# A change to a kernel

A Trainium2 kernel in Tile for eight cores. Each change is traced through the code before it is run; then its result is given, and at the end why.

## The inputs

From the reference program:

~~~python
D_MODEL = 1024
BATCH = 1
SEQ = 1024
DEPTH = 1
ATTN_HEADS = 8
ATTN_HEAD_DIM = 64
ATTN_V_DIM = 2 * ATTN_HEAD_DIM
ATTN_WIDTH = ATTN_HEADS * 2 * ATTN_HEAD_DIM
Q_BLOCK = 128
CONV_WIDTH = 512
CONV_K = 3
POOL_WINDOWS = (2, 4, 8, 16)
POOL_GROUP = 128
POOL_WIDTH = POOL_GROUP * len(POOL_WINDOWS)
N_BRANCH = 3
D_FF = -(-8 * D_MODEL // (3 * 256)) * 256
EPS = 1e-6
OFF_Q = 0
OFF_K = OFF_Q + ATTN_WIDTH
OFF_V = OFF_K + ATTN_WIDTH
OFF_CB = OFF_V + ATTN_WIDTH
OFF_CC = OFF_CB + CONV_WIDTH
OFF_CH = OFF_CC + CONV_WIDTH
OFF_POOL = OFF_CH + CONV_WIDTH
OFF_GATE = OFF_POOL + POOL_WIDTH
IN_COLS = OFF_GATE + N_BRANCH * D_MODEL
kernel_name = "hybrid_diffattn_conv_pool_gated"
_drawn_inputs = setup_float32
def setup_float32(seed: int = 0) -> dict:
    key = jax.random.key(0)
    ks = jax.random.split(key, 24)
    f32 = jnp.float32
    nrm = lambda k, shape, fan_in: jax.random.normal(k, shape, f32) * fan_in ** -0.5
    gain = lambda k, shape: 1.0 + 0.02 * jax.random.normal(k, shape, f32)
    L, D = DEPTH, D_MODEL
    return {
        "x": jax.random.normal(ks[0], (BATCH, SEQ, D), f32),
        "g_pre_mix": gain(ks[1], (L, D)),
        "w_in": nrm(ks[2], (L, D, IN_COLS), D),
        "b_gate": 0.02 * jax.random.normal(ks[3], (L, N_BRANCH * D), f32),
        "lambda_q1": 0.1 * jax.random.normal(ks[4], (L, ATTN_HEAD_DIM), f32),
        "lambda_k1": 0.1 * jax.random.normal(ks[5], (L, ATTN_HEAD_DIM), f32),
        "lambda_q2": 0.1 * jax.random.normal(ks[6], (L, ATTN_HEAD_DIM), f32),
        "lambda_k2": 0.1 * jax.random.normal(ks[7], (L, ATTN_HEAD_DIM), f32),
        "subln_g": gain(ks[8], (L, ATTN_V_DIM)),
        "w_attn_proj": nrm(ks[9], (L, ATTN_WIDTH, D), ATTN_WIDTH),
        "conv_w": nrm(ks[10], (L, CONV_K, CONV_WIDTH), CONV_K),
        "w_conv_proj": nrm(ks[11], (L, CONV_WIDTH, D), CONV_WIDTH),
        "pool_w": nrm(ks[12], (L, len(POOL_WINDOWS), POOL_GROUP, POOL_GROUP), POOL_GROUP),
        "pool_scale": 1.0 + 0.1 * jax.random.normal(ks[13], (L, POOL_WIDTH), f32),
        "w_pool_proj": nrm(ks[14], (L, POOL_WIDTH, D), POOL_WIDTH),
        "w_out": nrm(ks[15], (L, D, D), D),
        "g_post_mix": gain(ks[16], (L, D)),
        "g_pre_ffn": gain(ks[17], (L, D)),
        "w_gate_up": nrm(ks[18], (L, D, 2 * D_FF), D),
        "w_down": nrm(ks[19], (L, D_FF, D), D_FF),
        "g_post_ffn": gain(ks[20], (L, D)),
    }
def setup_float32(seed=0):
    import zlib
    import numpy as np
    out = dict(_drawn_inputs(seed))
    spreads = {}
    factors = {'b_gate': 8.0,
     'lambda_k1': 4.161,
     'lambda_q2': 4.429,
     'subln_g': 6.254,
     'g_post_mix': 3.472,
     'g_pre_ffn': 3.462,
     'g_post_ffn': 18.538,
     'pool_scale': 2.692}
    for name, (base, spread) in spreads.items():
        noise = np.random.default_rng([zlib.crc32(name.encode()), seed]).standard_normal(out[name].shape)
        drawn = base * np.exp(spread * noise) if base else spread * noise
        out[name] = __import__('jax').numpy.asarray(drawn.astype(out[name].dtype))
    for name, factor in factors.items():
        out[name] = (out[name] * factor).astype(out[name].dtype)
    return out
def setup_inputs():
    return {k: jnp.asarray(v).astype(jnp.bfloat16) for k, v in setup_float32(0).items()}
~~~

## The kernel

This version passes the check below.

~~~python
import numpy as np
from concourse import mybir
import concourse.bass as bass
from concourse.libnrt import PhysicalAddress, get_dma_mask_from_physical, logical_to_physical_core_id
BF = mybir.dt.bfloat16
F32 = mybir.dt.float32
AF = mybir.ActivationFunctionType
ALU = mybir.AluOpType
AX = mybir.AxisListType
ET = mybir.EngineType
G8 = [list(range(8))]
EPS = 1e-6
NEG = -30000.0
OFF_Q, OFF_K, OFF_V = 0, 1024, 2048
OFF_CB, OFF_CC, OFF_CH, OFF_POOL, OFF_GATE = 3072, 3584, 4096, 4608, 5120
DFF = 2816
KB = 1024
PIECES = ((0, 384), (384, 256), (640, 256), (896, 128))
def input_shard_spec():
    return {}
def _bands():
    bf = mybir.dt.np(BF)
    t = np.zeros((8, 128, 8, 128), np.float64)
    a = np.arange(128)
    dist = a[None, :] - a[:, None]
    for r in range(8):
        w = 2 ** (r // 2 + 1)
        t[r, :, 0] = dist == 1
        t[r, :, 1] = dist == 2
        t[r, :, 2] = dist + 128 == 1
        t[r, :, 3] = dist + 128 == 2
        t[r, :, 4] = ((dist >= 0) & (dist < w)) / w - (dist == 0)
        t[r, :, 5] = (dist + 128 < w) / w
        first = ((dist >= 0) & (dist < w)) / np.minimum(a + 1, w)[None, :] - (dist == 0)
        t[r, :, 6] = first.astype(bf).astype(np.float64)
        t[r, :, 7] = first - t[r, :, 6]
    return t.astype(bf)
def kernel(tc, ins, outs):
    nc = tc.nc
    out = outs[0]
    sync, act, dve, pool, pe = nc.sync, nc.scalar, nc.vector, nc.gpsimd, nc.tensor
    btab = nc.inline_tensor(_bands(), name="band_table")
    w_in = ins["w_in"][0]
    x_in = ins["x"][0]
    pid = sync.partition_id()
    with (
        tc.sbuf_pool(name="big", bufs=1) as big,
        tc.sbuf_pool(name="mix", bufs=1) as mix,
        tc.sbuf_pool(name="con", bufs=1) as con,
        tc.sbuf_pool(name="tmp", bufs=2) as tmp,
        tc.psum_pool(name="ps", bufs=1) as psp,
        tc.manual_schedule(),
    ):
        def bt(shape, dt, name, off):
            return big.tile(shape, dt, name=name, offset=off)
        def mt(shape, dt, name, off, **kw):
            return mix.tile(shape, dt, name=name, offset=off, **kw)
        def ps1(shape=(128, 512), dt=F32):
            return psp.tile(list(shape), dt, name="b1", tag="b1", bufs=4)
        def pso(dt=F32):
            return ps1((128, 128), dt)[:]
        def ps2():
            return psp.tile([128, 1024], F32, name="b2", tag="b2", bufs=2)
        xsh = [bt([128, 4, 1024], BF, f"xs{h}", 8 * h * KB) for h in range(2)]
        xs = lambda i: xsh[i // 4][:, i % 4, :]
        xT = bt([128, 8, 1024], BF, "xT", 16 * KB)
        wi = bt([128, 8, 1024], BF, "wi", 32 * KB)
        wap = bt([128, 8, 1024], BF, "wap", 48 * KB)
        wcp = bt([128, 4, 1024], BF, "wcp", 64 * KB)
        wpp = bt([128, 4, 1024], BF, "wpp", 72 * KB)
        wo = bt([128, 8, 1024], BF, "wo", 80 * KB)
        guf = [bt([128, 8, 2, 512], BF, f"gu{b}", (96 + 16 * b) * KB) for b in range(3)]
        T = 144
        def ld_x(i):
            sync.dma_start(out=xs(i), in_=x_in[i * 128:(i + 1) * 128, :])
        def ld_w(dst0, n, src0, mul):
            sync.dma_start(
                out=wi[:, :, dst0:dst0 + n],
                in_=w_in[:, bass.ds(pid * mul + src0, n)].rearrange("(k p) n -> p k n", p=128),
            )
        quad = con.tile([128, 128], F32, name="quad")
        rows = con.tile([32, 128], BF, name="rows")
        R_GPRE, R_GFFN, R_PSC, R_BG, R_SUB, R_LAM = 0, 8, 16, 20, 23, 24
        pool.memset(rows[:], 0.0)
        ident = con.tile([128, 128], BF, name="ident")
        maskn = con.tile([128, 128], BF, name="maskn")
        pool.memset(ident[:], 0.0)
        pool.affine_select(out=ident[:], in_=ident[:], compare_op=ALU.not_equal, fill=1.0,
                           base=0, pattern=[[-1, 128]], channel_multiplier=1)
        ones = con.tile([128, 128], F32, name="ones")
        pool.memset(ones[:], 1.0)
        pool.memset(maskn[:], 0.0)
        pool.affine_select(out=maskn[:], in_=maskn[:], compare_op=ALU.is_ge, fill=NEG,
                           base=0, pattern=[[-1, 128]], channel_multiplier=1)
        mhalf = con.tile([128, 1], F32, name="mhalf")
        pool.memset(mhalf[:], -0.5)
        epst = con.tile([128, 1], F32, name="epst")
        pool.memset(epst[:], EPS)
        pool.memset(quad[:], 0.0)
        for k in range(-3, 4):
            pool.affine_select(out=quad[:], in_=quad[:], compare_op=ALU.not_equal, fill=1.0,
                               base=32 * k, pattern=[[-1, 128]], channel_multiplier=1)
        def row(r, src, n=1, w=128):
            sync.dma_start(out=rows[r:r + n, 0:w], in_=src)
        vec = lambda nm: ins[nm][0].rearrange("(c p) -> c p", p=128)
        ld_x(0)
        row(R_GPRE, vec("g_pre_mix"), 8)
        for i in range(1, 4):
            ld_x(i)
        ld_w(0, 128, OFF_Q, 128)
        ld_w(128, 128, OFF_K, 128)
        row(R_SUB, ins["subln_g"][0:1, :])
        row(R_BG, ins["b_gate"][0][bass.ds(pid * 384, 384)].rearrange("(c p) -> c p", p=128), 3)
        ld_w(256, 128, OFF_V, 128)
        row(R_LAM, ins["lambda_q1"][0:1, :], 1, 64)
        row(R_LAM + 1, ins["lambda_k1"][0:1, :], 1, 64)
        ld_x(4)
        row(R_LAM + 2, ins["lambda_q2"][0:1, :], 1, 64)
        row(R_LAM + 3, ins["lambda_k2"][0:1, :], 1, 64)
        ld_x(5)
        row(R_PSC, vec("pool_scale"), 4)
        row(R_GFFN, vec("g_pre_ffn"), 8)
        ld_x(6)
        ld_x(7)
        ld_w(384, 64, OFF_CB, 64)
        ld_w(448, 64, OFF_POOL, 64)
        ld_w(512, 64, OFF_CC, 64)
        ld_w(576, 64, OFF_CH, 64)
        cwb = con.tile([128, 3, 64], BF, name="cwb")
        sync.dma_start(out=cwb[:], in_=ins["conv_w"][0:1, :, bass.ds(pid * 64, 64)].to_broadcast([128, 3, 64]))
        ld_w(640, 384, OFF_GATE, 384)
        bands = mt([128, 8, 128], BF, "bands", 23 * KB)
        sync.dma_start(out=bands[:], in_=btab[bass.ds(pid, 1), :, :, :].rearrange("o p a b -> (o p) a b"))
        xown = con.tile([128, 1024], BF, name="xown")
        gpm = con.tile([128, 1024], BF, name="gpm")
        gpf = con.tile([128, 256], BF, name="gpf")
        poolw = mt([128, 4, 128], BF, "poolw", 25 * KB)
        sync.dma_start(out=xown[:], in_=x_in[bass.ds(pid * 128, 128), :])
        sync.dma_start(out=poolw[:], in_=ins["pool_w"][0].rearrange("g c d -> c g d"))
        sync.dma_start(out=wcp[:], in_=ins["w_conv_proj"][0].rearrange("(k p) n -> p k n", p=128))
        sync.dma_start(out=wpp[:], in_=ins["w_pool_proj"][0].rearrange("(k p) n -> p k n", p=128))
        for nm_, t_ in (("w_attn_proj", wap), ("w_out", wo)):
            for hf_ in range(2):
                sync.dma_start(out=t_[:, hf_ * 4:(hf_ + 1) * 4, :],
                               in_=ins[nm_][0][hf_ * 512:(hf_ + 1) * 512, :].rearrange("(k p) n -> p k n", p=128))
        sync.dma_start(out=gpm[:], in_=ins["g_post_mix"][0:1, :].to_broadcast([128, 1024]))
        for q in range(4):
            sync.dma_start(out=gpf[q * 32:(q + 1) * 32, :], in_=ins["g_post_ffn"][0:1, q * 256:(q + 1) * 256].to_broadcast([32, 256]))
        wgu = ins["w_gate_up"][0]
        def ld_gu(t, b):
            n = min(512, DFF - b * 512)
            for u in range(2):
                sync.dma_start(out=t[:, :, u, :n],
                               in_=wgu[:, u * DFF + b * 512:u * DFF + b * 512 + n].rearrange("(k p) n -> p k n", p=128))
        for b in range(3):
            ld_gu(guf[b], b)
        def rstd_of(dst, ss):
            pool.tensor_scalar(out=dst, in0=ss, scalar1=EPS, scalar2=None, op0=ALU.add)
            pool.tensor_tensor(out=dst, in0=dst, in1=mhalf[:].to_broadcast(list(dst.shape)), op=ALU.pow)
        cols = con.tile([128, 32], F32, name="cols")
        gpre = cols[:, R_GPRE:R_GPRE + 8]
        gffn = cols[:, R_GFFN:R_GFFN + 8]
        psc = cols[:, R_PSC:R_PSC + 4]
        bgh = con.tile([128, 3], F32, name="bgh")
        subs = con.tile([128, 1], F32, name="subs")
        nlam = con.tile([128, 1], F32, name="nlam")
        gprec = con.tile([128, 8], F32, name="gprec")
        def warm(cnt, one=False):
            p = ps1() if one else ps2()
            for n in range(cnt):
                pe.matmul(p[:, 0:128], ident[:], maskn[:], start=True, stop=True)
        def small_g():
            p = psp.tile([128, 2048], BF, name="b2", tag="b2", bufs=2)
            pe.transpose(p[:, 0:8], rows[0:8, :], ident[0:8, 0:8])
            dve.tensor_copy(out=gprec[:], in_=p[:, 0:8])
        lp = con.tile([64, 2], F32, name="lp")
        def small_rest():
            p = ps1((128, 32), BF)
            pe.transpose(p[:], rows[:], ident[0:32, 0:32])
            dve.tensor_copy(out=cols[:], in_=p[:])
            for j in range(2):
                pool.tensor_tensor(out=lp[:, j:j + 1], in0=cols[0:64, R_LAM + 2 * j:R_LAM + 2 * j + 1],
                                   in1=cols[0:64, R_LAM + 2 * j + 1:R_LAM + 2 * j + 2], op=ALU.mult)
        def small_lam():
            p = ps1((128, 2))
            pe.matmul(p[:], ones[0:64, :], lp[:], start=True, stop=True)
            lexp = con.tile([128, 2], F32, name="lexp")
            act.activation(out=lexp[:], in_=p[:], func=AF.Exp)
            dve.scalar_tensor_tensor(out=nlam[:], in0=lexp[:, 1:2], scalar=-0.2, in1=lexp[:, 0:1], op0=ALU.add, op1=ALU.subtract)
            dve.tensor_scalar(out=subs[:], in0=cols[:, R_SUB:R_SUB + 1], scalar1=0.8, scalar2=None, op0=ALU.mult)
            dve.tensor_scalar(out=bgh[:], in0=cols[:, R_BG:R_BG + 3], scalar1=0.5, scalar2=None, op0=ALU.mult)
        xss = con.tile([128, 8], F32, name="xss")
        xr = con.tile([128, 8], F32, name="xr")
        Rb = bt([128, 512], F32, "Rb", 4 * KB)
        dg = bt([128, 4, 128], F32, "dg", 6 * KB)
        def junk_of(eng, w=1024):
            n = "ja" if eng is act else "jd"
            return tmp.tile([128, 1024], BF, name=n, tag=n, bufs=1)[:, :w]
        def sq(i, eng):
            junk = junk_of(eng)
            if eng is act:
                act.activation(out=junk, in_=xs(i), func=AF.Square, scale=1.0 / 32, accum_out=xss[:, i:i + 1])
            else:
                dve.scalar_tensor_tensor(out=junk, in0=xs(i), scalar=1.0 / 1024, in1=xs(i),
                                         op0=ALU.mult, op1=ALU.mult, accum_out=xss[:, i:i + 1])
        def rs4(h):
            s = slice(4 * h, 4 * h + 4)
            rstd_of(xr[:, s], xss[:, s])
        def xfirst():
            pts = [ps1((128, 1024), BF) for _ in range(4)]
            for i in range(4):
                for c in range(8):
                    pe.transpose(pts[c // 2][:, (c % 2) * 512 + i * 128:(c % 2) * 512 + (i + 1) * 128], xs(i)[:, c * 128:(c + 1) * 128], ident[:])
                sq(i, dve if i % 2 else act)
            rs4(0)
            for c in (0, 4, 1, 5, 2, 6, 3, 7):
                src = pts[c // 2][:, (c % 2) * 512:(c % 2) * 512 + 512]
                if c < 4:
                    dve.tensor_scalar(out=xT[:, c, 0:512], in0=src, scalar1=gprec[:, c:c + 1], scalar2=None, op0=ALU.mult)
                else:
                    act.activation(out=xT[:, c, 0:512], in_=src, func=AF.Copy, scale=gprec[:, c:c + 1])
        def rmm():
            for i in range(4):
                dve.tensor_scalar(out=dg[:, i, :], in0=ident[:], scalar1=xr[:, i:i + 1], scalar2=None, op0=ALU.mult)
            p = ps1()
            for i in range(4):
                pe.matmul(p[:, i * 128:(i + 1) * 128], ones[:], dg[:, i, :], start=True, stop=True)
            act.copy(out=Rb[:], in_=p[:])
        def xnorm1():
            rs4(1)
        def xscale1():
            for i in range(4, 8):
                dve.tensor_scalar(out=xs(i), in0=xs(i), scalar1=xr[:, i:i + 1], scalar2=None, op0=ALU.mult)
        def xtrans1(c0, c1):
            for c in range(c0, c1, 2):
                pt = ps1((128, 1024), BF)
                for cc_ in range(2):
                    for j in range(4):
                        pe.transpose(pt[:, (4 * cc_ + j) * 128:(4 * cc_ + j + 1) * 128], xsh[1][:, j, (c + cc_) * 128:(c + cc_ + 1) * 128], ident[:])
                for cc_ in range(2):
                    d = xT[:, c + cc_, 512:1024]
                    sr = pt[:, cc_ * 512:(cc_ + 1) * 512]
                    if c % 4 == 0:
                        dve.tensor_scalar(out=d, in0=sr, scalar1=gprec[:, c + cc_:c + cc_ + 1], scalar2=None, op0=ALU.mult)
                    else:
                        act.activation(out=d, in_=sr, func=AF.Copy, scale=gprec[:, c + cc_:c + cc_ + 1])
        qT = bt([128, 1024], BF, "qT", (T + 0) * KB)
        kT = bt([128, 1024], BF, "kT", (T + 2) * KB)
        V = bt([128, 8, 128], BF, "V", (T + 4) * KB)
        def proj_T(col, h):
            p = ps1()
            for n, k in enumerate((0, 4, 1, 5, 2, 6, 3, 7)):
                pe.matmul(p[:], wi[:, k, col:col + 128], xT[:, k, h * 512:(h + 1) * 512], start=(n == 0), stop=(n == 7))
            return p
        def qk(h, col, dst):
            p = proj_T(col, h)
            d = dst[:, h * 512:(h + 1) * 512]
            if h == 0:
                return lambda: dve.scalar_tensor_tensor(out=d, in0=p[:], scalar=1.0 if col else 0.125, in1=Rb[:], op0=ALU.mult, op1=ALU.mult)
            if col:
                dve.tensor_copy(out=d, in_=p[:])
            else:
                act.activation(out=d, in_=p[:], func=AF.Copy, scale=0.125)
        def v_(h):
            p = ps1()
            for j in range(4):
                s = 4 * h + j
                for k in range(8):
                    pe.matmul(p[:, j * 128:(j + 1) * 128], xT[:, k, s * 128:(s + 1) * 128], wi[:, k, 256:384],
                              start=(k == 0), stop=(k == 7))
            if h:
                act.copy(out=V[:, 4:8, :], in_=p[:].rearrange("p (a b) -> p a b", a=4))
            else:
                for j in range(4):
                    act.activation(out=V[:, j, :], in_=p[:, j * 128:(j + 1) * 128], func=AF.Copy, scale=xr[:, j:j + 1])
        GP = bt([128, 8, 128], BF, "GP", 0)
        Uc = bt([128, 8, 64], F32, "Uc", 2 * KB)
        UW = bt([128, 3, 8, 64], BF, "UW", 8 * KB)
        cps = bt([128, 8, 128], BF, "cps", 11 * KB)
        def cp(h, b):
            p = ps1()
            for j in range(2):
                s = 4 * h + 2 * b + j
                for k in range(8):
                    pe.matmul(p[:, j * 256:(j + 1) * 256], xT[:, k, s * 128:(s + 1) * 128], wi[:, k, 384:640],
                              start=(k == 0), stop=(k == 7))
            hc = tmp.tile([128, 2, 64], F32, name="hc")
            s0 = 4 * h + 2 * b
            pv = p[:].rearrange("p (a b) -> p a b", a=2)
            if h:
                act.copy(out=GP[:, s0:s0 + 2, :], in_=pv[:, :, 0:128])
                act.copy(out=hc[:], in_=pv[:, :, 192:256])
                dve.tensor_tensor(out=Uc[:, s0:s0 + 2, :], in0=pv[:, :, 128:192], in1=hc[:], op=ALU.mult)
            else:
                for j in range(2):
                    r = xr[:, s0 + j:s0 + j + 1]
                    act.activation(out=GP[:, s0 + j, :], in_=pv[:, j, 0:128], func=AF.Copy, scale=r)
                    act.activation(out=hc[:, j, :], in_=pv[:, j, 192:256], func=AF.Copy, scale=r)
                for j in range(2):
                    r = xr[:, s0 + j:s0 + j + 1]
                    dve.scalar_tensor_tensor(out=Uc[:, s0 + j, :], in0=pv[:, j, 128:192], scalar=r, in1=hc[:, j, :],
                                             op0=ALU.mult, op1=ALU.mult)
        def taps():
            for j in range(3):
                pool.tensor_tensor(out=UW[:, j], in0=Uc[:], in1=cwb[:, j:j + 1, :].to_broadcast([128, 8, 64]), op=ALU.mult)
        def convpool():
            f = lambda t: t.rearrange("p a b -> p (a b)")
            p = ps1()
            pe.matmul(p[:], ident[:], f(UW[:, 2]), start=True, stop=False)
            pe.matmul(p[:], bands[:, 0, :], f(UW[:, 1]), start=False, stop=False)
            pe.matmul(p[:], bands[:, 1, :], f(UW[:, 0]), start=False, stop=False)
            pe.matmul(p[:, 64:], bands[:, 2, :], f(UW[:, 1, 0:7]), start=False, stop=False)
            pe.matmul(p[:, 64:], bands[:, 3, :], f(UW[:, 0, 0:7]), start=False, stop=True)
            dve.tensor_tensor(out=cps[:, :, 0:64], in0=p[:].rearrange("p (a b) -> p a b", a=8), in1=GP[:, :, 0:64], op=ALU.mult)
            p = ps1()
            pe.matmul(p[:, 0:64], bands[:, 6, :], GP[:, 0, 64:128], start=True, stop=False)
            pe.matmul(p[:, 0:64], bands[:, 7, :], GP[:, 0, 64:128], start=False, stop=True)
            p3 = p[:].rearrange("p (a b) -> p a b", a=8)
            pe.matmul(p3[:, 1:8, :], bands[:, 4, :], GP[:, 1:8, 64:128], start=True, stop=False)
            pe.matmul(p3[:, 1:8, :], bands[:, 5, :], GP[:, 0:7, 64:128], start=False, stop=True)
            act.copy(out=cps[:, :, 64:128], in_=p3)
        ats = bt([128, 8, 128], BF, "ats", (T + 14) * KB)
        atr = mt([128, 8, 128], BF, "atr", 13 * KB)
        cpr = mt([128, 2, 512], BF, "cpr", 15 * KB)
        gts = mt([128, 3, 8, 128], BF, "gts", 0)
        gtr = mt([128, 24, 128], BF, "gtr", 17 * KB)
        def gate(h, g):
            p = proj_T(640 + g * 128, h)
            t = tmp.tile([128, 512], F32, name="gt", tag="f32s", bufs=2)
            if h == 0:
                dve.tensor_tensor(out=t[:], in0=p[:], in1=Rb[:], op=ALU.mult)
            act.activation(out=t[:], in_=p[:] if h else t[:], func=AF.Tanh, scale=0.5, bias=bgh[:, g:g + 1])
            fins.append(lambda: dve.tensor_scalar(out=gts[:, g, 4 * h:4 * h + 4, :].rearrange("p a b -> p (a b)"), in0=t[:],
                                                  scalar1=0.5, scalar2=0.5, op0=ALU.mult, op1=ALU.add))
        fins = []
        def fin():
            for f in fins:
                f()
            fins.clear()
        st_ = {}
        def S(i):
            W = (i + 1) * 128
            if i < 4:
                s = ps2()
                sc = [s[:, 0:W], s[:, 512:512 + W]]
            else:
                sc = [ps2()[:, 0:W] for _ in range(2)]
            for c in range(2):
                for n0 in range(0, W, 512):
                    n = min(512, W - n0)
                    pe.matmul(sc[c][:, n0:n0 + n], qT[c * 64:(c + 1) * 64, i * 128:W], kT[c * 64:(c + 1) * 64, n0:n0 + n],
                              start=True, stop=(n0 + n < W))
            for c in range(2):
                pe.matmul(sc[c][:, i * 128:W], ident[:], maskn[:], start=False, stop=True)
            nm = tmp.tile([128, 2], F32, name="nm")
            ll = tmp.tile([128, 2], F32, name="ll")
            if i < 4:
                dve.tensor_reduce(out=nm[:], in_=s[:].rearrange("p (c w) -> p c w", c=2)[:, :, 0:W], axis=AX.X, op=ALU.max, negate=True)
            Ps = []
            for c in range(2):
                if i >= 4:
                    dve.tensor_reduce(out=nm[:, c:c + 1], in_=sc[c], axis=AX.X, op=ALU.max, negate=True)
                P = big.tile([128, 1024], BF, name=f"P{c}", tag=f"P{c}", offset=(T + 6 + 4 * c) * KB, bufs=2)
                act.activation(out=P[:, :W], in_=sc[c], func=AF.Exp, bias=nm[:, c:c + 1], accum_out=ll[:, c:c + 1])
                Ps.append(P)
            st_[i] = (Ps, ll)
        def DD(i):
            Ps, ll = st_[i]
            W = (i + 1) * 128
            rr = tmp.tile([128, 1], F32, name="rr")
            dve.reciprocal(out=rr[:], in_=ll[:, 1:2])
            cf = tmp.tile([128, 1], F32, name="cf")
            dve.tensor_scalar(out=cf[:], in0=ll[:, 0:1], scalar1=rr[:], scalar2=nlam[:], op0=ALU.mult, op1=ALU.mult)
            dve.scalar_tensor_tensor(out=Ps[0][:, :W], in0=Ps[1][:, :W], scalar=cf[:], in1=Ps[0][:, :W], op0=ALU.mult, op1=ALU.add)
            le = tmp.tile([128, 1], F32, name="le", tag="le", bufs=4)
            pool.tensor_scalar(out=le[:], in0=ll[:, 0:1], scalar1=ll[:, 0:1], scalar2=EPS, op0=ALU.mult, op1=ALU.mult)
            st_[i] = (Ps[0], le)
        def PT(i):
            Pd, le = st_[i]
            PTt = mix.tile([128, 8, 128], BF, name="PT", tag="PT", offset=6 * KB, bufs=2)
            st_[i] = (PTt, le)
            p = ps1((128, 1024), BF)
            for j in range(i + 1):
                pe.transpose(p[:, j * 128:(j + 1) * 128], Pd[:, j * 128:(j + 1) * 128], ident[:])
            d = PTt[:].rearrange("p a b -> p (a b)")
            W = (i + 1) * 128
            if i in (2, 4, 5):
                act.copy(out=d[:, :W], in_=p[:, :W])
            else:
                dve.tensor_copy(out=d[:, :W], in_=p[:, :W])
        def PV(i):
            PTt, le = st_[i]
            o = pso()
            for j in range(i + 1):
                pe.matmul(o, PTt[:, j, :], V[:, j, :], start=(j == 0), stop=(j == i))
            oj = tmp.tile([128, 128], F32, name="oj")
            oc = tmp.tile([128, 128], F32, name="oc")
            dve.tensor_copy(out=oc[:], in_=o)
            os_ = tmp.tile([128, 1], F32, name="os")
            orr = tmp.tile([128, 1], F32, name="orr")
            act.activation(out=oj[:], in_=oc[:], func=AF.Square, scale=float(128 ** -0.5), accum_out=os_[:])
            pool.tensor_tensor(out=orr[:], in0=os_[:], in1=le[:], op=ALU.add)
            pool.tensor_tensor(out=orr[:], in0=orr[:], in1=mhalf[:], op=ALU.pow)
            st_[i] = (oc[:], orr)
        def yn(i):
            o, orr = st_[i]
            y = tmp.tile([128, 128], BF, name="y")
            dve.tensor_scalar(out=y[:], in0=o, scalar1=orr[:], scalar2=None, op0=ALU.mult)
            st_[i] = y
        def Y(i):
            yt = pso(BF)
            pe.transpose(yt, st_[i][:], ident[:])
            act.activation(out=ats[:, i, :], in_=yt, func=AF.Copy, scale=subs[:])
        st = con.tile([128, 16], F32, name="st")
        cc2 = mt([128, 4, 128], BF, "cc2", 10 * KB)
        pp2 = mt([128, 4, 128], BF, "pp2", 11 * KB)
        pq = mt([128, 4, 128], BF, "pq", 12 * KB)
        v3 = lambda t: t.rearrange("p (a b) -> p a b", b=128)
        m1 = mt([128, 1024], F32, "m1", 23 * KB)
        m2 = mt([128, 1024], F32, "m2", 0)
        mT = mt([128, 8, 128], BF, "mT", 4 * KB)
        def projD(wt, yt, nk, use, two=False, hs=(0, 1)):
            for h in hs:
                p = ps2()[:, 0:512] if two else ps1()
                for d in range(4):
                    for k in range(nk):
                        pe.matmul(p[:, d * 128:(d + 1) * 128], wt[:, k, (4 * h + d) * 128:(4 * h + d + 1) * 128], yt[:, k, :],
                                  start=(k == 0), stop=(k == nk - 1))
                use(h, p)
        def cptrans():
            for dst, lo in ((pp2, 64), (cc2, 0)):
                p = ps1((128, 512), BF)
                for j in range(4):
                    pe.transpose(p[:, j * 128:(j + 1) * 128], cpr[:, lo // 64, j * 128:(j + 1) * 128], ident[:])
                if lo:
                    act.copy(out=dst[:].rearrange("p a b -> p (a b)"), in_=p[:])
                else:
                    dve.tensor_copy(out=dst[:].rearrange("p a b -> p (a b)"), in_=p[:])
            p = ps1()
            for g in range(4):
                pe.matmul(p[:, g * 128:(g + 1) * 128], poolw[:, g, :], pp2[:, g, :], start=True, stop=True)
            dve.tensor_tensor(out=pq[:], in0=v3(p[:]), in1=psc.rearrange("p (a o) -> p a o", o=1).to_broadcast([128, 4, 128]), op=ALU.mult)
        def cproj(h):
            def use(h, p):
                dve.tensor_tensor(out=v3(m1[:])[:, 4 * h:4 * h + 4], in0=v3(p[:]), in1=gtr[:, 8 + 4 * h:12 + 4 * h, :], op=ALU.mult)
            projD(wcp, cc2, 4, use, hs=(h,))
        def pproj(h):
            def use(h, p):
                sl = slice(512 * h, 512 * h + 512)
                dve.tensor_tensor(out=v3(m2[:])[:, 4 * h:4 * h + 4], in0=v3(p[:]), in1=gtr[:, 16 + 4 * h:20 + 4 * h, :], op=ALU.mult)
                pool.tensor_tensor(out=m1[:, sl], in0=m1[:, sl], in1=m2[:, sl], op=ALU.add)
            projD(wpp, pq, 4, use, hs=(h,))
        with tc.collective(replica_groups=G8, shared_outs=[cpr[:], atr[:], gtr[:]], sems=3) as cc:
            warm(18)
            small_g()
            xfirst()
            fq = qk(0, 0, qT)
            rmm()
            sq(4, dve)
            sq(5, dve)
            fq()
            sq(6, act)
            qk(0, 128, kT)()
            sq(7, act)
            small_rest()
            v_(0)
            xnorm1()
            small_lam()
            S(0); xscale1(); S(1); DD(0)
            cp(0, 0); PT(0); xtrans1(0, 4); DD(1); cp(0, 1); PV(0)
            S(2); yn(0); xtrans1(4, 8); PT(1); DD(2); qk(1, 0, qT); Y(0); PV(1)
            act.activation(out=junk_of(act), in_=xown[:], func=AF.Square, scale=1.0 / 32, accum_out=st[:, 0:1])
            S(3); yn(1); qk(1, 128, kT); PT(2); DD(3); v_(1); Y(1); PV(2)
            S(7); yn(2); cp(1, 0); PT(3); cp(1, 1); taps(); DD(7); Y(2); PV(3)
            S(6); yn(3); gate(0, 0); PT(7); DD(6); fin(); convpool(); Y(3); PV(7)
            inc = cc.remote_dma_broadcast_einops(cpr[:].rearrange("p t (r c) -> p t r c", r=8), cps[:].rearrange("p s (t c) -> p s t c", t=2),
                                                 remote_sem=cc.sems[0], rearrange="R p S t c -> S p t R c")
            cc.wait_inc(cc.sems[0], inc, acquire=[cpr[:]])
            S(5); yn(7); gate(0, 1); PT(6); DD(5); gate(0, 2); Y(7); PV(6)
            S(4); yn(6); fin(); gate(1, 0); PT(5); DD(4); gate(1, 1); Y(6); PV(5)
            yn(5); fin(); PT(4); gate(1, 2); PV(4); Y(5); fin(); cptrans()
            inc = cc.remote_dma_broadcast_einops(gtr[:].rearrange("p (r g) c -> p r g c", g=3), gts[:], remote_sem=cc.sems[2], rearrange="R p g S c -> S p R g c")
            cc.wait_inc(cc.sems[2], inc, acquire=[gtr[:]])
            yn(4); Y(4)
            gul = [bt([128, 8, 2, 512 if b < 2 else 256], BF, f"gu{3 + b}", 16 * b * KB) for b in range(3)]
            act.copy(out=gul[0][0:1, 0, 0, 0:1], in_=ats[0:1, 4, 0:1])
            inc = cc.remote_dma_broadcast_einops(atr[:], ats[:], remote_sem=cc.sems[1], rearrange="R p S c -> S p R c")
            cc.wait_inc(cc.sems[1], inc, acquire=[atr[:]])
            cproj(0)
            cproj(1)
            pproj(0)
            pproj(1)
        for b in range(3):
            ld_gu(gul[b], 3 + b)
        gus = guf + gul
        wd = [bt([128, 4, 1024], BF, f"wd{k}", (48 + 8 * k) * KB) for k in (2, 3, 0, 1)]
        wd.append(bt([128, 4, 1024], BF, "wd4", 80 * KB))
        wd.append(bt([128, 2, 1024], BF, "wd5", 88 * KB))
        for k in range(6):
            n = 4 if k < 5 else 2
            sync.dma_start(out=wd[k][:], in_=ins["w_down"][0][k * 512:k * 512 + n * 128, :].rearrange("(k p) n -> p k n", p=128))
        def use(h, p):
            for q in range(2):
                g = slice(4 * h + 2 * q, 4 * h + 2 * q + 2)
                dve.tensor_tensor(out=v3(m2[:])[:, g], in0=v3(p)[:, 2 * q:2 * q + 2], in1=gtr[:, g, :], op=ALU.mult)
            for q in range(2):
                s = slice(512 * h + 256 * q, 512 * h + 256 * q + 256)
                g = slice(4 * h + 2 * q, 4 * h + 2 * q + 2)
                dve.tensor_tensor(out=mT[:, g, :].rearrange("p a b -> p (a b)"), in0=m1[:, s], in1=m2[:, s], op=ALU.add)
        projD(wap, atr, 8, use, True, hs=(0,))
        projD(wap, atr, 8, use, True, hs=(1,))
        mg = mt([128, 1024], BF, "mg", 10 * KB)
        hT = mt([128, 8, 128], BF, "hT", 8 * KB)
        sx = con.tile([128, 3, 4], F32, name="sx")
        sm = con.tile([128, 4], F32, name="sm")
        D1 = mt([128, 128], BF, "D1", 6 * KB)
        dr = mt([128, 128], F32, "dr", 6 * KB + 512)
        R2 = mt([128, 128], F32, "R2", 7 * KB)
        hTn = mt([128, 8, 128], BF, "hTn", 13 * KB)
        NP = len(PIECES)
        wops = [None] * NP
        def wout(n, k0=0, k1=8):
            lo, w = PIECES[n]
            if k0 == 0:
                wops[n] = ps1()
            for k in range(k0, k1):
                pe.matmul(wops[n][:, :w], mT[:, k, :], wo[:, k, lo:lo + w], start=(k == 0), stop=(k == 7))
        def wsq(n):
            lo, w = PIECES[n]
            act.activation(out=junk_of(act, w), in_=wops[n][:, :w], func=AF.Square, scale=1.0 / 32, accum_out=sx[:, 0, n:n + 1])
        def wmg(n):
            lo, w = PIECES[n]
            dve.tensor_tensor(out=mg[:, lo:lo + w], in0=wops[n][:, :w], in1=gpm[:, lo:lo + w], op=ALU.mult)
        def wxg(n):
            lo, w = PIECES[n]
            s = slice(lo, lo + w)
            dve.scalar_tensor_tensor(out=junk_of(dve, w), in0=mg[:, s], scalar=2.0 / 1024, in1=xown[:, s], op0=ALU.mult, op1=ALU.mult,
                                     accum_out=sx[:, 2, n:n + 1])
        def wsm(n):
            lo, w = PIECES[n]
            act.activation(out=junk_of(act, w), in_=mg[:, lo:lo + w], func=AF.Square, scale=1.0 / 32, accum_out=sx[:, 1, n:n + 1])
        pool.tensor_scalar(out=st[:, 0:1], in0=st[:, 0:1], scalar1=EPS, scalar2=None, op0=ALU.add)
        wout(0, 0, 4)
        wout(1, 0, 4)
        wout(0, 4, 8)
        wsq(0); wmg(0); wxg(0)
        wout(1, 4, 8)
        wsq(1); wmg(1); wsm(0); wxg(1)
        wout(2)
        wsq(2); wmg(2); wsm(1); wxg(2)
        dve.tensor_reduce(out=sm[:, 0:1], in_=sx[:, 0, 0:3], axis=AX.X, op=ALU.add)
        dve.tensor_scalar(out=sm[:, 0:1], in0=sm[:, 0:1], scalar1=EPS, scalar2=None, op0=ALU.add)
        wout(3)
        hps = [psp.tile([128, 1024], F32, name="b2", tag="b2", bufs=2) for _ in range(2)]
        hp = lambda c: hps[c // 4][:, (c % 4) // 2 * 512 + (c % 2) * 128:(c % 4) // 2 * 512 + (c % 2) * 128 + 128]
        for c in range(8):
            pe.matmul(hp(c), xown[:, c * 128:(c + 1) * 128], ident[:], start=(c % 2 == 0), stop=False)
        wsq(3)
        pool.tensor_tensor(out=st[:, 1:2], in0=sm[:, 0:1], in1=sx[:, 0, 3:4], op=ALU.add)
        pool.tensor_tensor(out=st[:, 2:3], in0=st[:, 1:2], in1=mhalf[:], op=ALU.pow)
        r1 = st[:, 2:3]
        wmg(3)
        wsm(2)
        wxg(3)
        warm(8, True)
        dve.tensor_scalar(out=D1[:], in0=ident[:], scalar1=r1, scalar2=None, op0=ALU.mult)
        for c in range(8):
            pe.matmul(hp(c), mg[:, c * 128:(c + 1) * 128], D1[:], start=False, stop=(c % 2 == 1))
        wsm(3)
        for c in range(0, 8, 2):
            pt = hps[c // 4][:, (c % 4) // 2 * 512:(c % 4) // 2 * 512 + 256]
            if c % 4:
                for j in range(2):
                    act.activation(out=hT[:, c + j, :], in_=pt[:, j * 128:(j + 1) * 128], func=AF.Copy, scale=gffn[:, c + j:c + j + 1])
            else:
                dve.tensor_tensor(out=hT[:, c:c + 2, :], in0=v3(pt), op=ALU.mult,
                                  in1=gffn[:, c:c + 2].rearrange("p (a o) -> p a o", o=1).to_broadcast([128, 2, 128]))
        dve.reciprocal(out=st[:, 3:4], in_=st[:, 1:2])
        dve.tensor_reduce(out=sm[:, 1:3], in_=sx[:, 1:3, :], axis=AX.X, op=ALU.add)
        dve.tensor_scalar(out=st[:, 5:6], in0=sm[:, 1:2], scalar1=st[:, 3:4], scalar2=st[:, 0:1], op0=ALU.mult, op1=ALU.add)
        dve.tensor_scalar(out=st[:, 6:7], in0=sm[:, 2:3], scalar1=r1, scalar2=st[:, 5:6], op0=ALU.mult, op1=ALU.add)
        pool.tensor_tensor(out=st[:, 4:5], in0=st[:, 6:7], in1=mhalf[:], op=ALU.pow)
        r2 = st[:, 4:5]
        dve.tensor_scalar(out=dr[:], in0=ident[:], scalar1=r2, scalar2=None, op0=ALU.mult)
        xm4 = mt([128, 4, 256], F32, "xm4", 23 * KB)
        def resid(n):
            g, q = n // 4, n % 4
            gs, qs = slice(g * 32, (g + 1) * 32), slice(q * 256, (q + 1) * 256)
            dve.scalar_tensor_tensor(out=xm4[q * 32:(q + 1) * 32, g, :], in0=mg[gs, qs], scalar=r1[gs], in1=xown[gs, qs], op0=ALU.mult, op1=ALU.add)
        hf = mt([128, 22, 128], BF, "hf", 17 * KB)
        for b in range(6):
            nb = 4 if b < 5 else 2
            pgu = []
            rh = hTn if b else hT
            for u in range(2):
                if b == 0 and u:
                    p = ps1()
                    pe.matmul(p[:, 0:128], ones[:], dr[:], start=True, stop=True)
                    act.copy(out=R2[:], in_=p[:, 0:128])
                    dve.tensor_tensor(out=hTn[:], in0=hT[:], in1=R2[:].rearrange("p (o b) -> p o b", o=1).to_broadcast([128, 8, 128]), op=ALU.mult)
                p = ps2() if u else ps1()
                for j in range(nb):
                    for k in range(8):
                        pe.matmul(p[:, j * 128:(j + 1) * 128], gus[b][:, k, u, j * 128:(j + 1) * 128], rh[:, k, :],
                                  start=(k == 0), stop=(k == 7))
                pgu.append(p)
            n = nb * 128
            t = tmp.tile([128, 512], F32, name="ft", tag="f32s", bufs=2)
            gin = pgu[0][:, :n]
            if b == 0:
                rb4 = R2[:].rearrange("p (o b) -> p o b", o=1).to_broadcast([128, 4, 128])
                gin = mt([128, 512], F32, "g0", 0)[:]
                dve.tensor_tensor(out=v3(gin), in0=v3(pgu[0][:, :n]), in1=rb4, op=ALU.mult)
            act.activation(out=t[:, :n], in_=gin, func=AF.Tanh, scale=0.5)
            t2 = tmp.tile([128, 512], F32, name="ft2", tag="f32s", bufs=2)
            dve.scalar_tensor_tensor(out=t2[:, :n], in0=t[:, :n], scalar=1.0, in1=gin, op0=ALU.add, op1=ALU.mult)
            if b == 0:
                dve.tensor_tensor(out=v3(t2[:]), in0=v3(t2[:]), in1=rb4, op=ALU.mult)
            dve.scalar_tensor_tensor(out=hf[:, 4 * b:4 * b + nb, :].rearrange("p a b -> p (a b)"), in0=t2[:, :n], scalar=0.5,
                                     in1=pgu[1][:, :n], op0=ALU.mult, op1=ALU.mult)
            for r in range(3 * b, min(16, 3 * b + 3)):
                resid(r)
        fg = mt([128, 4, 256], F32, "fg", 0)
        ob = mt([128, 4, 256], BF, "ob", 4 * KB)
        ss = con.tile([128, 8], F32, name="ss")
        oall = [bt([128, 8, 256], BF, f"oall{g}", (96 + 4 * g) * KB) for g in range(4)]
        oview = out[0].rearrange("(r g s) (q c) -> g q s r c", r=8, g=4, q=4)
        def norm_a(g):
            sg = ps2()
            pe.matmul(sg[:, 0:1], quad[:], ss[:, g:g + 1], start=True, stop=True)
            act.activation(out=ss[:, 4 + g:5 + g], in_=sg[:, 0:1], func=AF.Sqrt, bias=epst[:])
            dve.reciprocal(out=ss[:, 4 + g:5 + g], in_=ss[:, 4 + g:5 + g])
            dve.scalar_tensor_tensor(out=ob[:, g, :], in0=fg[:, g, :], scalar=ss[:, 4 + g:5 + g], in1=xm4[:, g, :], op0=ALU.mult, op1=ALU.add)
        def send(cc, g):
            for arm in tc.SwitchCoreId([ET.Pool, ET.SP], n=128):
                first = arm.logical - arm.logical % 8
                phys = [logical_to_physical_core_id(first + r, 0, trn_type="TRN2") for r in range(8)]
                masks = [get_dma_mask_from_physical(p, phys[0]) for p in phys]
                rank = arm.logical % 8
                root = PhysicalAddress.from_phys(phys[0])
                cc.remote_dma(oall[g][:, rank, :], ob[:, g, :], remote_sem=cc.sems[g],
                              pid=root.pnc, routing_id=root.rid, dma_engine_mask=masks[rank])
                if rank == 0:
                    cc.wait_inc(cc.sems[g], sum(bin(m).count("1") for m in masks), acquire=[oall[g][:]])
                    for q in range(4):
                        sync.dma_start(out=oview[g, q], in_=oall[g][q * 32:(q + 1) * 32, :, :])
        with tc.collective(replica_groups=G8, shared_outs=[o[:] for o in oall], sems=4) as cc:
            for g in range(4):
                p = ps1()
                for f in range(22):
                    for q in range(4):
                        pe.matmul(p[q * 32:(q + 1) * 32, 0:256], hf[:, f, g * 32:(g + 1) * 32], wd[f // 4][:, f % 4, q * 256:(q + 1) * 256],
                                  start=(f == 0), stop=(f == 21))
                    if g and f == 7:
                        norm_a(g - 1)
                        send(cc, g - 1)
                act.activation(out=junk_of(act, 256), in_=p[:, 0:256], func=AF.Square, scale=1.0 / 32, accum_out=ss[:, g:g + 1])
                dve.tensor_tensor(out=fg[:, g, :], in0=p[:, 0:256], in1=gpf[:], op=ALU.mult)
            norm_a(3)
            send(cc, 3)
~~~

## The check

Each version is built for the chip and then run in the instruction-level simulator with its race detector on. The run must end, and the outputs must be finite and agree with the reference within bounds. A version can fail by a data race, a semaphore race, a deadlock, NaN or inf, wrong values, a read of memory that it has not written, or a refusal by the build. The simulator fills memory that was never written with NaN and refuses most reads of bytes that still belong to an earlier tile. Tile gives a tile its slot at its first write; tiles of one tag take their slots in the order in which the code first writes them, while other ready work may be reordered; a deadlock over slots is found when the kernel is built.

## Change 1, to the kernel above

~~~diff
--- before.py
+++ after.py
@@ -114,6 +114,7 @@
         ld_w(256, 128, OFF_V, 128)
         row(R_LAM, ins["lambda_q1"][0:1, :], 1, 64)
         row(R_LAM + 1, ins["lambda_k1"][0:1, :], 1, 64)
+        ld_w(640, 384, OFF_GATE, 384)
         ld_x(4)
         row(R_LAM + 2, ins["lambda_q2"][0:1, :], 1, 64)
         row(R_LAM + 3, ins["lambda_k2"][0:1, :], 1, 64)
@@ -128,7 +129,6 @@
         ld_w(576, 64, OFF_CH, 64)
         cwb = con.tile([128, 3, 64], BF, name="cwb")
         sync.dma_start(out=cwb[:], in_=ins["conv_w"][0:1, :, bass.ds(pid * 64, 64)].to_broadcast([128, 3, 64]))
-        ld_w(640, 384, OFF_GATE, 384)
         bands = mt([128, 8, 128], BF, "bands", 23 * KB)
         sync.dma_start(out=bands[:], in_=btab[bass.ds(pid, 1), :, :, :].rearrange("o p a b -> (o p) a b"))
         xown = con.tile([128, 1024], BF, name="xown")
@@ -152,8 +152,7 @@
             for u in range(2):
                 sync.dma_start(out=t[:, :, u, :n],
                                in_=wgu[:, u * DFF + b * 512:u * DFF + b * 512 + n].rearrange("(k p) n -> p k n", p=128))
-        for b in range(3):
-            ld_gu(guf[b], b)
+        ld_gu(guf[0], 0)
         def rstd_of(dst, ss):
             pool.tensor_scalar(out=dst, in0=ss, scalar1=EPS, scalar2=None, op0=ALU.add)
             pool.tensor_tensor(out=dst, in0=dst, in1=mhalf[:].to_broadcast(list(dst.shape)), op=ALU.pow)
@@ -440,10 +439,13 @@
             for g in range(4):
                 pe.matmul(p[:, g * 128:(g + 1) * 128], poolw[:, g, :], pp2[:, g, :], start=True, stop=True)
             dve.tensor_tensor(out=pq[:], in0=v3(p[:]), in1=psc.rearrange("p (a o) -> p a o", o=1).to_broadcast([128, 4, 128]), op=ALU.mult)
-        def cproj(h):
+        def cproj(h, two=False):
             def use(h, p):
-                dve.tensor_tensor(out=v3(m1[:])[:, 4 * h:4 * h + 4], in0=v3(p[:]), in1=gtr[:, 8 + 4 * h:12 + 4 * h, :], op=ALU.mult)
-            projD(wcp, cc2, 4, use, hs=(h,))
+                late = lambda: dve.tensor_tensor(out=v3(m1[:])[:, 4 * h:4 * h + 4], in0=v3(p[:]), in1=gtr[:, 8 + 4 * h:12 + 4 * h, :], op=ALU.mult)
+                lates.append(late) if two else late()
+            lates = []
+            projD(wcp, cc2, 4, use, two, hs=(h,))
+            return lates[0] if two else None
         def pproj(h):
             def use(h, p):
                 sl = slice(512 * h, 512 * h + 512)
@@ -464,29 +466,31 @@
             sq(7, act)
             small_rest()
             v_(0)
-            xnorm1()
-            small_lam()
-            S(0); xscale1(); S(1); DD(0)
-            cp(0, 0); PT(0); xtrans1(0, 4); DD(1); cp(0, 1); PV(0)
-            S(2); yn(0); xtrans1(4, 8); PT(1); DD(2); qk(1, 0, qT); Y(0); PV(1)
+            S(0); S(1); small_lam(); xnorm1()
+            gate(0, 0); DD(0); gate(0, 1); PT(0); DD(1); xscale1(); gate(0, 2); PV(0); PT(1); fin()
+            xtrans1(0, 4); yn(0); S(2); cp(0, 0); PV(1); Y(0); DD(2)
+            xtrans1(4, 8); yn(1); cp(0, 1); PT(2); Y(1); S(3); qk(1, 0, qT); PV(2)
             act.activation(out=junk_of(act), in_=xown[:], func=AF.Square, scale=1.0 / 32, accum_out=st[:, 0:1])
-            S(3); yn(1); qk(1, 128, kT); PT(2); DD(3); v_(1); Y(1); PV(2)
-            S(7); yn(2); cp(1, 0); PT(3); cp(1, 1); taps(); DD(7); Y(2); PV(3)
-            S(6); yn(3); gate(0, 0); PT(7); DD(6); fin(); convpool(); Y(3); PV(7)
+            DD(3); yn(2); qk(1, 128, kT); PT(3); Y(2)
+            S(7); v_(1); PV(3); cp(1, 0); yn(3); DD(7); cp(1, 1); taps(); Y(3); PT(7)
+            S(6); convpool()
             inc = cc.remote_dma_broadcast_einops(cpr[:].rearrange("p t (r c) -> p t r c", r=8), cps[:].rearrange("p s (t c) -> p s t c", t=2),
                                                  remote_sem=cc.sems[0], rearrange="R p S t c -> S p t R c")
             cc.wait_inc(cc.sems[0], inc, acquire=[cpr[:]])
-            S(5); yn(7); gate(0, 1); PT(6); DD(5); gate(0, 2); Y(7); PV(6)
-            S(4); yn(6); fin(); gate(1, 0); PT(5); DD(4); gate(1, 1); Y(6); PV(5)
-            yn(5); fin(); PT(4); gate(1, 2); PV(4); Y(5); fin(); cptrans()
+            act.copy(out=guf[1][0:1, 0, 0, 0:1], in_=cps[0:1, 7, 64:65])
+            for b in (1, 2):
+                ld_gu(guf[b], b)
+            PV(7); DD(6); gate(1, 0); yn(7); PT(6); S(5); fin(); Y(7); PV(6); DD(5)
+            gate(1, 1); yn(6); PT(5); S(4); fin(); Y(6); PV(5); DD(4)
+            gate(1, 2); yn(5); cptrans(); PT(4); fin(); Y(5)
             inc = cc.remote_dma_broadcast_einops(gtr[:].rearrange("p (r g) c -> p r g c", g=3), gts[:], remote_sem=cc.sems[2], rearrange="R p g S c -> S p R g c")
             cc.wait_inc(cc.sems[2], inc, acquire=[gtr[:]])
-            yn(4); Y(4)
+            PV(4); yn(4); cproj_mm = cproj(0, True); Y(4)
             gul = [bt([128, 8, 2, 512 if b < 2 else 256], BF, f"gu{3 + b}", 16 * b * KB) for b in range(3)]
             act.copy(out=gul[0][0:1, 0, 0, 0:1], in_=ats[0:1, 4, 0:1])
             inc = cc.remote_dma_broadcast_einops(atr[:], ats[:], remote_sem=cc.sems[1], rearrange="R p S c -> S p R c")
             cc.wait_inc(cc.sems[1], inc, acquire=[atr[:]])
-            cproj(0)
+            cproj_mm()
             cproj(1)
             pproj(0)
             pproj(1)
~~~

### Trace

1. The hunks, in the diff's order.
- `ld_w(640, 384, OFF_GATE, 384)` moves earlier on the sync queue. It writes `wi[:, :, 640:1024]`.
- The loop over `ld_gu(guf[b], b)` shrinks to `ld_gu(guf[0], 0)`. `guf[1]` and `guf[2]` are left for later.
- `cproj` gains `two`. It then uses a `b2` PSUM tile and returns the multiply into `m1` as a lambda.
- The attention schedule is rewritten. This touches tags `b1` (4), `b2` (2), `P0`/`P1` (2), `PT` (2), `nm`, `ll`, `oc`, `y` (2), `le` (4) and `f32s` (2), the list `fins`, and the order of `small_lam` and `xnorm1`.
- After the `cpr` broadcast there is a new `act.copy` into `guf[1]`, followed by the loads of `guf[1]` and `guf[2]`.
- `cproj(0, True)` comes before `Y(4)`, and `cproj_mm()` comes after the `atr` wait.

2. Moved gate weights. `gate(0, 0)` reads `wi[:, k, 640:768]`. The bytes come from the moved `ld_w`, which still precedes that read, with the same source slice and destination. No other load writes columns 640 to 1023. This closes.

3. Inputs of the early gates. `gate(0, 0)` reads `xT[:, k, 0:512]` from `xfirst`, `Rb` from `rmm`, and `bgh`. `bgh` is written in `small_lam()`, which now runs after `S(1)` and before the gates. `DD(0)` needs `nlam`, also from `small_lam()`. `S(0)` and `S(1)` read only columns 0:256 of `qT` and `kT`, written by `fq()` and `qk(0, 128, kT)()`. `xscale1` needs `xr[:, 4:8]` from `xnorm1`, placed earlier. All names are written before their reads.

4. `P0`/`P1`, two slots each. First writes run S0, S1, S2, S3, S7, S6, S5, S4. S2 needs P of 0 finished: `PT(0)` is on the gate line, before `S(2)`. S3 needs `PT(1)`, which is on that same gate line. S7 needs `PT(2)`, S6 needs `PT(3)`, S5 needs `PT(7)`, S4 needs `PT(6)`. Each is earlier in the text. `ll` also holds, since its last readers are in `DD`: `DD(0)` precedes `S(2)` and `DD(1)` precedes `S(3)`.

5. `PT`, two slots. PT2 needs `PV(0)`, PT3 needs `PV(1)`, PT7 needs `PV(2)`, PT6 needs `PV(3)`, PT5 needs `PV(7)`, PT4 needs `PV(6)`. Each comes earlier. For `oc`, PV2 needs `yn(0)`, PV3 `yn(1)`, PV7 `yn(2)`, PV6 `yn(3)`, PV5 `yn(7)`, PV4 `yn(6)`; all are earlier. `y` needs `Y(0)` before `yn(2)`, and that holds.

6. `f32s`, two slots. In `gate` the tile is `t = tmp.tile([128, 512], F32, name="gt", tag="f32s", bufs=2)`. Its last reader is not issued in `gate`: `fins.append(lambda: dve.tensor_scalar(... in0=t[:] ...))` is issued only by `fin()`. How many such tiles are pending at once?
- The old order had `gate(0, 0)` then `fin()`; then `gate(0, 1)`, `gate(0, 2)`, `fin()`; then `gate(1, 0)`, `gate(1, 1)`, `fin()`; then `gate(1, 2)`, `fin()`. The maximum was two, equal to the slots.
- The new line is `gate(0, 0); DD(0); gate(0, 1); PT(0); DD(1); xscale1(); gate(0, 2); PV(0); PT(1); fin()`. Three gates precede the only `fin()`.

7. The same line by hand. `gate(0, 0)` first writes t0 into slot 0 by `dve.tensor_tensor(out=t[:], in0=p[:], in1=Rb[:], ...)`. `gate(0, 1)` writes t1 into slot 1. `gate(0, 2)` has `h == 0`, so its DVE multiply is the first write of t2 and needs slot 0. Slot 0 is free only once every accessor of t0 is done, and one accessor is the `tensor_scalar` to `gts[:, 0, 0:4, :]` inside `fin()`. That instruction is on the same engine and later in the text. So DVE stands at the write of t2, waiting for a read that DVE would issue only afterwards.

8. Could the finishing read be pulled ahead? It depends only on the Tanh of `gate(0, 0)`, so a scheduler free to reorder could do it. The kernel runs under `tc.manual_schedule()`, and the lambdas in `fins` exist only to place the finishing multiply by hand, so the written order is taken as the issue order. The Trainium skill's ScalarE/VectorE FIFO statement (its PSUM page) supports the hardware side: the DVE queue does not let a later instruction pass a waiting one. What `manual_schedule` does is not printed, which leaves some doubt.

9. Does another tile or slot rescue it? `ft` and `ft2` of the FFN share the tag but are first written much later, and `bufs=2` is explicit. Giving t2 the slot of t1 does not help, because t1's reader is in the same `fin()`. The cycle is not closed by any line.

10. The later gates. `gate(1, 0)` then `fin()`, `gate(1, 1)` then `fin()`, `gate(1, 2)` then `fin()`: one pending at a time, fine.

11. `guf[1]` and `guf[2]`. The `act.copy` writes `guf[1][0:1, 0, 0, 0:1]` from `cps[0:1, 7, 64:65]`, written by `convpool()`. It is one BF16 element in SBUF at partition 0, legal for ScalarE. The load of `guf[1]` then overwrites that element, and Tile orders that write after write. The FFN reads `gus[1]` much later. This closes.

12. `cproj(0, True)`. It reads `cc2`, written in `cptrans()` on an earlier line, and `wcp`. Its tile is a `ps2` slot, whose earlier holders are the tiles of `S(4)` and `S(5)`, already consumed. The late multiply runs before `projD(wap, ...)` needs both `b2` slots in turn, and `projD` for `h = 0` can use the other slot. `m1` at 23 KB covers `bands` and `poolw`, both last read by `convpool` and `cptrans`. `cproj_mm` reads `gtr` after its acquire. This closes.

13. Overlays in `big`: `GP`, `Uc`, `Rb` and `dg` lie in `xs0`, last read in `xfirst`; `UW` and `cps` lie in `xs1`, last read by `xtrans1(4, 8)`, before `taps()` and `convpool()`. This closes.

14. Weighing. The one open fault is step 7: three `f32s` tiles against two slots, with the reader that frees slot 0 behind the writer that wants it on DVE. It is met early and on every run if text order is kept, and a slot deadlock is found when the kernel is built. The forecast is a deadlock; the only escape is a reordering that `manual_schedule` appears to exclude.

Verdict before the run: it deadlocks (chance of passing: 5 in 100).

### Result

The version deadlocked.

~~~text
concourse.bass_interp.DeadlockException: Deadlock detected!
Tile gt_489 (needed by I-490, InstTensorTensor from kernel.py::330) is waiting for a slot of tag 'f32s' of pool 'tmp' (bufs=2); all of that tag's slots are held by gt_443, gt_462.
Tile b1_521 (needed by I-522, InstMatmult from kernel.py::238) is waiting for a slot of tag 'b1' (without tag= or offset=, a tile's tag is its name) of pool 'ps' (bufs=4); all of that tag's slots are held by b1_480, b1_492, b1_503, b1_510.
If the tiles on a line above must be live at the same time, raise bufs= for their tag or give some of them another tag.
Core 0, ins I-491, InstActivation from kernel.py::331 deadlocked waiting for instruction I-490, InstTensorTensor from kernel.py::330 to complete in instruction I-491
Core 0, ins I-496, InstTensorCopy from kernel.py::397 deadlocked waiting for instruction I-490, InstTensorTensor from kernel.py::330 to start in instruction I-496
Core 0, ins I-499, InstActivation from kernel.py::400 deadlocked waiting for instruction I-496, InstTensorCopy from kernel.py::397 to complete in instruction I-499
Core 0, ins I-499, InstActivation from kernel.py::400 deadlocked waiting for instruction I-491, InstActivation from kernel.py::331 to start in instruction I-499
Core 0, ins I-500, InstTensorTensor from kernel.py::401 deadlocked waiting for instruction I-499, InstActivation from kernel.py::400 to complete in instruction I-500
Core 0, ins I-501, InstTensorTensor from kernel.py::402 deadlocked waiting for instruction I-500, InstTensorTensor from kernel.py::401 to complete in instruction I-501
Core 0, ins I-506, InstTensorCopy from kernel.py::389 deadlocked waiting for instruction I-496, InstTensorCopy from kernel.py::397 to start in instruction I-506
Core 0, ins I-507, InstTensorScalarPtr from kernel.py::332 deadlocked waiting for instruction I-506, InstTensorCopy from kernel.py::389 to start in instruction I-507
[cut]
~~~

## Trying a fix

Steps 6 and 7 found this. gt_443, gt_462 and gt_489 are the tiles of gate(0, 0), gate(0, 1) and gate(0, 2). I-490 is the DVE multiply that first writes gt_489, and I-507 is the first fin() read behind it. The full b1 slots follow from that stall; the message is cut.

~~~diff
--- before.py
+++ after.py
@@ -468,5 +468,5 @@
             v_(0)
             S(0); S(1); small_lam(); xnorm1()
-            gate(0, 0); DD(0); gate(0, 1); PT(0); DD(1); xscale1(); gate(0, 2); PV(0); PT(1); fin()
+            gate(0, 0); DD(0); gate(0, 1); PT(0); DD(1); xscale1(); fin(); gate(0, 2); PV(0); PT(1); fin()
             xtrans1(0, 4); yn(0); S(2); cp(0, 0); PV(1); Y(0); DD(2)
             xtrans1(4, 8); yn(1); cp(0, 1); PT(2); Y(1); S(3); qk(1, 0, qT); PV(2)
~~~

The added fin() issues the reads of the first two f32s tiles before gate(0, 2) writes the third, so at most two are pending; the closing fin() handles the third. Those reads wait only for Tanh activations already issued. No space is added and the list is cleared each time. The later gates hold one tile each. The remaining risk is a fault hidden further down, in the b2 tile of cproj(0, True) or the late guf loads; recounting both finds none. Chance of passing: 88 in 100.

The patched version passed the check.

The run confirms that flushing the first two gates before `gate(0, 2)` is enough, and that no second fault hid behind the stall; the patched version was not run on a chip. It cures the fault and keeps every move of the change. DVE's multiply in `gate(0, 2)` now stands behind both finishing reads. A `fin()` directly after the Tanh of `gate(0, 0)` would also free a slot.

## Why change 1 failed

Where the written order is kept, a slot whose last reader is on the same engine as its next first write is freed for that write only if the reader is placed ahead of it. The rule comes from the message together with the code. The first kernel had the same `gate` and stayed safe because at most two gates were issued between one `fin()` and the next.

On a chip. The build stops while the instructions are being ordered, so no program exists and nothing reaches a chip.

The trace in hindsight. Steps 6 and 7 decided it. Step 8 left open whether `manual_schedule` keeps text order; the printed chain of waits to start settles that for these instructions. Its words "taken as the issue order" were an inference, since that code is not printed.

Step 12 is loose rather than wrong in "whose earlier holders are the tiles of `S(4)` and `S(5)`". For `i >= 4`, `S` takes two tiles with `[ps2()[:, 0:W] for _ in range(2)]`, so both latest holders of the two `b2` slots belong to `S(4)`. Their readers still come earlier in the text, so its closing holds, and the patched version passed with those lines unchanged.

To carry over. When a reschedule moves calls whose last tile read is deferred into a list, count the pending tiles of that tag between flushes and compare the count with `bufs`, checking that each flush is issued before the first write that needs its slot.
